# A change to a kernel

A Trainium2 kernel in Tile for eight cores. Each change is traced through the code before it is run; then its result is given, and at the end why.

## The inputs

From the reference program:

~~~python
D_MODEL = 1024
BATCH = 1
SEQ = 256
DEPTH = 2
N_MIXERS = 2
N_CONV_LAYERS = (DEPTH + 1) // 2
N_ATTN_LAYERS = DEPTH // 2
N_HEADS = 16
HEAD_DIM = D_MODEL // N_HEADS
MOBA_BLOCK = 256
MOBA_TOP_K = 3
Q_CHUNK = 64
CONV_WIDTH = 31
D_FF = 4 * D_MODEL
N_MOD = 6
EPS = 1e-6
kernel_name = "hybrid_conv_moba_adaln_trunk"
_drawn_inputs = setup_float32
def setup_float32(seed: int = 0) -> dict:
    key = jax.random.key(0)
    ks = iter(jax.random.split(key, 32))
    nrm = lambda shape, s: jax.random.normal(next(ks), shape, jnp.float32) * s
    D = D_MODEL
    return {
        "x": nrm((BATCH, SEQ, D), 1.0),
        "c": nrm((BATCH, D), 1.0),
        "ada_w": nrm((DEPTH, D, N_MOD * D), 0.5 * D ** -0.5),
        "ada_b": nrm((DEPTH, N_MOD * D), 0.02),
        "mix_norm_g": 1.0 + nrm((DEPTH, D), 0.1),
        "mlp_norm_g": 1.0 + nrm((DEPTH, D), 0.1),
        "conv_w_in": nrm((N_CONV_LAYERS, D, 2 * D), D ** -0.5),
        "conv_b_in": nrm((N_CONV_LAYERS, 2 * D), 0.02),
        "conv_dw": nrm((N_CONV_LAYERS, CONV_WIDTH, D), CONV_WIDTH ** -0.5),
        "conv_dw_b": nrm((N_CONV_LAYERS, D), 0.02),
        "conv_ln_g": 1.0 + nrm((N_CONV_LAYERS, D), 0.1),
        "conv_ln_b": nrm((N_CONV_LAYERS, D), 0.02),
        "conv_w_out": nrm((N_CONV_LAYERS, D, D), D ** -0.5),
        "conv_b_out": nrm((N_CONV_LAYERS, D), 0.02),
        "attn_w_qkv": nrm((N_ATTN_LAYERS, D, 3 * D), D ** -0.5),
        "attn_q_norm_g": 1.0 + nrm((N_ATTN_LAYERS, HEAD_DIM), 0.1),
        "attn_k_norm_g": 1.0 + nrm((N_ATTN_LAYERS, HEAD_DIM), 0.1),
        "attn_w_o": nrm((N_ATTN_LAYERS, D, D), D ** -0.5),
        "mlp_w1": nrm((DEPTH, D, D_FF), D ** -0.5),
        "mlp_w2": nrm((DEPTH, D_FF, D), D_FF ** -0.5),
    }
def setup_float32(seed=0):
    import zlib
    import numpy as np
    out = dict(_drawn_inputs(seed))
    spreads = {}
    factors = {'conv_b_in': 8.0,
     'conv_dw_b': 7.632,
     'conv_ln_b': 8.0,
     'conv_b_out': 8.0,
     'attn_q_norm_g': 8.0,
     'attn_k_norm_g': 6.435}
    for name, (base, spread) in spreads.items():
        noise = np.random.default_rng([zlib.crc32(name.encode()), seed]).standard_normal(out[name].shape)
        drawn = base * np.exp(spread * noise) if base else spread * noise
        out[name] = __import__('jax').numpy.asarray(drawn.astype(out[name].dtype))
    for name, factor in factors.items():
        out[name] = (out[name] * factor).astype(out[name].dtype)
    return out
def setup_inputs():
    return {k: jnp.asarray(v).astype(jnp.bfloat16) for k, v in setup_float32(0).items()}
~~~

## The kernel

This version passes the check below.

~~~python
import numpy as np
import ml_dtypes
import concourse.bass as bass
from concourse import mybir
from concourse.masks import make_identity
BF = mybir.dt.bfloat16
F32 = mybir.dt.float32
ALL = ("core_a", "core_b", "hbm")
A = mybir.ActivationFunctionType
OP = mybir.AluOpType
AX = mybir.AxisListType
ET = mybir.EngineType
G8 = [list(range(8))]
EPS = 1e-6
PIECES = ((0, 4), (4, 6), (6, 8))
def input_shard_spec():
    return {
        "c": (None, ALL),
        "ada_w": (None, ALL, None),
        "conv_dw": (None, None, ALL),
        "conv_dw_b": (None, ALL),
        "mlp_w1": (None, None, ALL),
        "mlp_w2": (None, ALL, None),
    }
def _alibi_rows():
    slopes = (2.0 ** (-8.0 * np.arange(1, 17) / 16)).astype(np.float32)
    full = slopes[:, None] * np.arange(256, dtype=np.float32)[None, :]
    parts, rest = [], full.copy()
    for _ in range(3):
        h = rest.astype(ml_dtypes.bfloat16)
        parts.append(h)
        rest = rest - h.astype(np.float32)
    rows = np.stack(parts, 0)
    return np.concatenate([rows[:, :, 0:128], rows], axis=2).reshape(3, 16 * 384)
def kernel(tc, ins, outs):
    nc = tc.nc
    P = 128
    with tc.sbuf_pool(name="sb", bufs=1) as sb, tc.psum_pool(name="psp", bufs=1) as psp:
        with tc.manual_schedule(engines={ET.SP, ET.PE, ET.DVE, ET.Activation, ET.Pool}):
            dst = {}
            def remote(name, shape, dt):
                dst[name] = sb.tile(shape, dt, name=name)
            for nme, n in (("maa", 16), ("mab", 24), ("mae", 8), ("maf", 16), ("mad", 24), ("mag", 8)):
                remote(nme, [P, 8, n], F32)
            for nme in ("ut", "ot"):
                remote(nme, [P, 8, 32], BF)
            for nme in "123":
                for i in range(2):
                    remote(f"hg{nme}{i}", [P, 4, 256], BF)
                remote("std" + nme, [P, 256], BF)
            remote("lnms", [P, 256], F32)
            remote("epsms", [P, 256], BF)
            for nme in "13":
                for i, (a, b) in enumerate(PIECES):
                    remote(f"rp{nme}{i}", [P, 8, 32 * (b - a)], BF)
            for i in range(3):
                remote(f"fin{i}", [P, 8, 256], BF)
            with tc.collective(replica_groups=G8, shared_outs=[t[:] for t in dst.values()], sems=len(dst)) as cc:
                _emit(tc, nc, ins, outs, sb, psp, P, dst, cc)
def _emit(tc, nc, ins, outs, sb, psp, P, dst, cc):
    V, S, T, G = nc.vector, nc.scalar, nc.tensor, nc.gpsimd
    def tile(shape, dt, name, tag=None):
        return sb.tile(shape, dt, name=name, tag=tag or name)
    cnt = [0]
    def psum(shape, dt, tag):
        cnt[0] += 1
        return psp.tile(shape, dt, tag=tag, name=f"{tag}_{cnt[0]}")
    free = list(cc.sems)
    def exchange(pieces):
        sent = []
        for d, s_, p, kind in pieces:
            sem = free.pop()
            sent.append((sem, cc.remote_dma_broadcast_einops(d, s_, remote_sem=sem, **{kind: p}), d))
        for sem, inc, d in sent:
            cc.wait_inc(sem, inc, acquire=[d])
    def gate(loads, ev):
        for ld in loads:
            tc.add_manual_dep(ld.ins, ev.ins.name, mybir.DependencyInfo(mybir.DependencyClass.Sync, mybir.DependencyReason.DATA), reason="pace loads")
    table = S.preload_act_table_set
    SILU, LNEXP, SIGM = "silu_and_others", "natural_log_exp_and_others", "sigmoid_and_others"
    adaw = tile([P, 2, 6144], BF, "adaw")
    def load_ada(l, j0, j1):
        return nc.sync.dma_start(out=adaw[:, l, j0 * P:j1 * P], in_=ins["ada_w"][l, :, j0 * P:j1 * P])
    load_ada(0, 0, 16)
    ct = tile([P, 1], BF, "ct")
    S.dma_start(out=ct[:], in_=ins["c"][0].rearrange("(p o) -> p o", o=1))
    table(SILU)
    va = tile([96, P], BF, "va")
    nc.sync.dma_start(out=va[:], in_=ins["ada_b"][:].rearrange("l (k p) -> (l k) p", p=P))
    vd = tile([31, P], BF, "vd")
    S.dma_start(out=vd[:], in_=ins["conv_dw"][0])
    vm = tile([17, P], BF, "vm")
    S.dma_start(out=vm[0:16, :], in_=ins["mix_norm_g"][:].rearrange("l (k p) -> (l k) p", p=P))
    xt = tile([P, 2, 1024], BF, "xt")
    for t in range(2):
        nc.sync.dma_start(out=xt[:, t, :], in_=ins["x"][0, t * P:(t + 1) * P, :])
    pid = nc.sync.partition_id()
    wci = tile([P, 8, 2, P], BF, "wci")
    def load_ci(q, h):
        src = ins["conv_w_in"][0].rearrange("(k p) (h n) -> p k h n", p=P, h=2)
        return nc.sync.dma_start(out=wci[:, 4 * q:4 * q + 4, h, :], in_=src[:, 4 * q:4 * q + 4, h, bass.ds(pid * 128, 128)])
    load_ci(0, 1)
    vi = tile([2, P], BF, "vi")
    nc.sync.dma_start(out=vi[:], in_=ins["conv_b_in"][0].rearrange("(h c) -> h c", h=2)[:, bass.ds(pid * 128, 128)])
    ident = tile([P, P], BF, "ident")
    make_identity(nc, ident[:])
    G.dma_start(out=vm[16:17, :], in_=ins["conv_dw_b"][:])
    vb = tile([48, P], BF, "vb")
    ones = tile([P, 256], BF, "ones")
    V.memset(ones[:], 1.0)
    plus8 = tile([P, 96], F32, "plus8")
    V.memset(plus8[:], 0.0)
    for c0 in (8, 32, 56, 80):
        V.memset(plus8[:, c0:c0 + 8], 0.125)
    onesm = tile([P, P], BF, "onesm")
    V.memset(onesm[:], 1.0 / 1024)
    bones = tile([P, P], BF, "bones")
    V.memset(bones[:], 0.0)
    V.memset(bones[0:64, 0:64], 1.0 / 64)
    V.memset(bones[64:128, 64:128], 1.0 / 64)
    epst = tile([P, 1], F32, "epst")
    V.memset(epst[:], EPS)
    lneps = tile([P, 1], F32, "lneps")
    V.memset(lneps[:], float(np.log(EPS)))
    esel = tile([P, P], BF, "esel")
    G.memset(esel[:], 0.0)
    G.memset(esel[0:1, :], 1.0)
    G.memset(esel[32:33, :], 1.0)
    upad = tile([P, 288], BF, "upad")
    V.memset(upad[:, 0:30], 0.0)
    V.memset(upad[:, 286:288], 0.0)
    dwc = tile([P, 32], BF, "dwc")
    V.memset(dwc[:, 31:32], 0.0)
    mst = tile([P, 32], BF, "mst")
    V.tensor_tensor(out=mst[:], in0=ident[:, 0:32], in1=ident[:, 32:64], op=OP.add)
    V.tensor_tensor(out=mst[:], in0=mst[:], in1=ident[:, 64:96], op=OP.add)
    V.tensor_tensor(out=mst[:], in0=mst[:], in1=ident[:, 96:128], op=OP.add)
    ones3 = tile([3, P], BF, "ones3")
    V.memset(ones3[:], 1.0)
    identf = tile([P, P], F32, "identf")
    V.tensor_copy(out=identf[:], in_=ident[:])
    pw = psum([P, 512], F32, "pW")
    def warm(n):
        for _ in range(n):
            T.matmul(pw[:, 0:256], lhsT=ones[:, 0:128], rhs=ones[:], start=True, stop=True)
    def rsqrt(out, in_):
        S.activation(out=out, in_=in_, func=A.Ln, bias=epst[0:in_.shape[0], :])
        return S.activation(out=out, in_=out, func=A.Exp, scale=-0.5)
    warm(12)
    cond = tile([P, 1], BF, "cond")
    S.activation(out=cond[:], in_=ct[:], func=A.Silu)
    table(LNEXP)
    pva = psum([P, 1024], BF, "pA")
    T.transpose(pva[:, 0:96], va[:], ident[0:96, 0:96])
    ab8 = tile([P, 96], F32, "ab8")
    V.scalar_tensor_tensor(out=ab8[:], in0=pva[:, 0:96], scalar=0.125, in1=plus8[:], op0=OP.mult, op1=OP.add)
    pvd = psum([P, 1024], BF, "pB")
    T.transpose(pvd[:, 0:31], vd[:], ident[0:31, 0:31])
    V.tensor_copy(out=dwc[:, 0:31], in_=pvd[:, 0:31])
    vmc = tile([P, 17], F32, "vmc")
    mixg = lambda l: vmc[:, l * 8:8 + l * 8]
    dwb = vmc[:, 16:17]
    dg = tile([P, 32, 32], BF, "dg")
    mods = tile([P, 96], F32, "mods")
    mod = lambda l, j: mods[:, l * 48 + j * 8:l * 48 + j * 8 + 8]
    mparts = {}
    def gemv(name, cols, tag):
        c0, c1 = cols
        n = c1 - c0
        pm = pw[:, 256:512] if tag is None else psum([P, 512], F32, tag)
        for i, c in enumerate(range(c0, c1)):
            l, j = c // 48, c % 48
            T.matmul(pm[:, i:i + 1], lhsT=adaw[:, l, j * P:(j + 1) * P], rhs=cond[:], start=True, stop=True)
        part = tile([P, n], F32, "mp" + name)
        ev = V.tensor_tensor(out=part[:], in0=pm[:, 0:n], in1=ab8[:, c0:c1], op=OP.add)
        allp = dst["ma" + name]
        mparts[name] = (allp, c0, n)
        return (allp[:], part[:], "R p f -> S p R f", "repeat"), ev
    def mods_sum(name):
        allp, c0, n = mparts[name]
        V.tensor_reduce(out=mods[:, c0:c0 + n], in_=allp[:].rearrange("p r f -> p f r"), axis=AX.X, op=OP.add)
    piece, ev = gemv("a", (0, 16), "pC")
    exchange([piece])
    lds = [load_ci(1, 1), load_ci(0, 0), load_ci(1, 0)]
    gate(lds[:1], ev)
    load_ada(0, 16, 40)
    xo = tile([32, 1024], BF, "xo")
    nc.sync.dma_start(out=xo[:], in_=ins["x"][0, bass.ds(pid * 32, 32), :])
    kb = tile([3, 768], BF, "kb")
    alibi_d = nc.inline_tensor(_alibi_rows(), name="alibi_rows")
    nc.sync.dma_start(out=kb[:], in_=alibi_d[:, bass.ds(pid * 768, 768)])
    wout = tile([P, 8, 1024], BF, "wout", "wo")
    def load_k(dst, src, q, n):
        return nc.sync.dma_start(out=dst[:, q * n:(q + 1) * n, :], in_=src.rearrange("(k p) n -> p k n", p=P)[:, q * n:(q + 1) * n, :])
    for q in range(2):
        load_k(wout, ins["conv_w_out"][0], q, 1)
    for q in range(2, 5):
        load_k(wout, ins["conv_w_out"][0], q, 1)
    cmask = tile([P, P], BF, "cmask")
    G.memset(cmask[:], 0.0)
    G.affine_select(out=cmask[:], in_=cmask[:], compare_op=OP.is_ge, fill=-1e30, base=0,
                    pattern=[[-1, P]], channel_multiplier=1)
    ptx = [psum([P, 4, 256], BF, "pD"), psum([P, 2, 256], BF, "pE"), psum([P, 2, 256], BF, "pG")]
    xT = lambda k: ptx[0][:, k, :] if k < 4 else ptx[k // 2 - 1][:, k % 2, :]
    pdw = psum([P, 32], F32, "pB")
    for g in range(4):
        for q in range(4):
            T.matmul(pdw[32 * q:32 * q + 32, 8 * g:8 * g + 8], lhsT=ident[:, 32 * g:32 * g + 32], rhs=dwc[:, q:32:4], start=True, stop=True, tile_position=(0, 32 * q))
    pvm = psum([P, 1024], BF, "pF")
    T.transpose(pvm[:, 0:17], vm[:], ident[0:17, 0:17])
    V.tensor_copy(out=vmc[:], in_=pvm[:, 0:17])
    dws = tile([P, 32], BF, "dws")
    V.tensor_copy(out=dws[:], in_=pdw[:])
    G.tensor_tensor(out=dg[:], in0=mst[:].unsqueeze(1).to_broadcast([P, 32, 32]), in1=dws[:].unsqueeze(2).to_broadcast([P, 32, 32]), op=OP.mult)
    kp = lambda nme: ins[nme][:].rearrange("l (k p) -> (l k) p", p=P)
    G.dma_start(out=vb[0:8, :], in_=kp("conv_ln_g"))
    G.dma_start(out=vb[8:16, :], in_=kp("conv_ln_b"))
    G.dma_start(out=vb[16:24, :], in_=kp("conv_b_out"))
    G.dma_start(out=vb[24:40, :], in_=kp("mlp_norm_g"))
    for i, nme in enumerate(("attn_q_norm_g", "attn_k_norm_g")):
        G.dma_start(out=vb[40 + i:41 + i, :].rearrange("o (h d) -> o h d", h=2), in_=ins[nme][:].unsqueeze(1).to_broadcast([1, 2, 64]))
    for t in range(2):
        for k in range(8):
            T.transpose(xT(k)[:, t * P:(t + 1) * P], xt[:, t, k * P:(k + 1) * P], ident[:])
    sq = tile([P, 3, 1024], BF, "sqx")
    ssx = tile([P, 3], F32, "ssx")
    rsx = tile([P, 2], F32, "rsx")
    S.activation(out=sq[:, 0, :], in_=xt[:, 0, :], func=A.Square, accum_out=ssx[:, 0:1])
    V.scalar_tensor_tensor(out=sq[:, 1, 0:512], in0=xt[:, 1, 512:1024], scalar=1.0, in1=xt[:, 1, 512:1024], op0=OP.mult, op1=OP.mult, accum_out=ssx[:, 2:3])
    S.activation(out=sq[:, 2, 0:512], in_=xt[:, 1, 0:512], func=A.Square, accum_out=ssx[:, 1:2])
    mods_sum("a")
    amul0 = tile([P, 8], F32, "amul0")
    V.tensor_tensor(out=amul0[:], in0=mod(0, 1), in1=mixg(0), op=OP.mult)
    shb0 = tile([P, 8], BF, "shb0")
    V.tensor_copy(out=shb0[:], in_=mod(0, 0))
    h0 = tile([P, 8, 256], BF, "h0")
    def evac0(k, eng):
        pt = xT(k)
        if eng is V:
            V.tensor_scalar(out=h0[:, k, :], in0=pt, scalar1=amul0[:, k:k + 1], scalar2=None, op0=OP.mult)
        else:
            S.activation(out=h0[:, k, :], in_=pt, func=A.Copy, scale=amul0[:, k:k + 1])
    evac0(0, V)
    V.tensor_tensor(out=ssx[:, 1:2], in0=ssx[:, 1:2], in1=ssx[:, 2:3], op=OP.add)
    rl_ = tile([P, 2], F32, "rlx")
    evac0(4, S)
    evac0(5, S)
    S.activation(out=rl_[:], in_=ssx[:, 0:2], func=A.Ln, bias=epst[:], scale=1.0 / 1024)
    S.activation(out=rsx[:], in_=rl_[:], func=A.Exp, scale=-0.5)
    table(SIGM)
    for k in (1, 2, 3, 6, 7):
        evac0(k, V)
    warm(2)
    pvi = psum([P, 1024], BF, "pA")
    T.transpose(pvi[:, 0:2], vi[:], ident[0:2, 0:2])
    pg = psum([P, 512], F32, "pF")
    prs = psum([P, 512], F32, "pC")
    for n, k in enumerate((0, 1, 2, 4, 5, 3, 6, 7)):
        if n == 6:
            for t in range(2):
                T.matmul(prs[:, t * P:(t + 1) * P], lhsT=rsx[:, t:t + 1].to_broadcast([P, P]), rhs=identf[:], start=True, stop=True)
        T.matmul(pg[:, 0:256], lhsT=wci[:, k, 1, :], rhs=h0[:, k, :], start=n == 0, stop=n == 7)
    pcs = [psum([P, 2], F32, "pD"), psum([P, 2], F32, "pE")]
    for h in (1, 0):
        for k in range(8):
            T.matmul(pcs[h][:, 0:1], lhsT=wci[:, k, h, :], rhs=shb0[:, k:k + 1], start=k == 0, stop=k == 7)
        if h == 1:
            pa = psum([P, 512], F32, "pG")
            for k in range(8):
                T.matmul(pa[:, 0:256], lhsT=wci[:, k, 0, :], rhs=h0[:, k, :], start=k == 0, stop=k == 7)
    bi = tile([P, 2], F32, "bi")
    V.tensor_copy(out=bi[:], in_=pvi[:, 0:2])
    cin = tile([P, 2], F32, "cin")
    V.tensor_tensor(out=cin[:, 1:2], in0=pcs[1][:, 0:1], in1=bi[:, 1:2], op=OP.add)
    rsb0 = tile([P, 256], F32, "rsb0")
    S.copy(out=rsb0[:], in_=prs[:, 0:256])
    gs = tile([P, 256], F32, "gs")
    V.tensor_tensor(out=gs[:], in0=pg[:, 0:256], in1=rsb0[:], op=OP.mult)
    sg = tile([P, 256], F32, "sg")
    S.activation(out=sg[:], in_=gs[:], func=A.Sigmoid, bias=cin[:, 1:2])
    table(LNEXP)
    as_ = tile([P, 256], F32, "as_")
    V.tensor_tensor(out=as_[:], in0=pa[:, 0:256], in1=rsb0[:], op=OP.mult)
    V.tensor_tensor(out=cin[:, 0:1], in0=pcs[0][:, 0:1], in1=bi[:, 0:1], op=OP.add)
    V.scalar_tensor_tensor(out=upad[:, 30:286], in0=as_[:], scalar=cin[:, 0:1], in1=sg[:], op0=OP.add, op1=OP.mult)
    u2 = tile([P, 256], BF, "u2")
    ut = dst["ut"]
    warm(3)
    ur = [tile([P, 284], BF, f"ur{g}") for g in range(4)]
    for g in range(4):
        pu = psum([P, 512], F32, ("pA", "pC", "pD", "pE")[g])
        for q in range(4):
            T.matmul(pu[32 * q:32 * q + 32, 0:284], lhsT=ident[:, 32 * g:32 * g + 32], rhs=upad[:, q:q + 284], start=True, stop=True, tile_position=(0, 32 * q))
        (S.copy if g % 2 == 0 else V.tensor_copy)(out=ur[g][:], in_=pu[:, 0:284])
    for hf in range(2):
        t0 = 128 * hf
        pc = psum([P, 512], F32, ("pF", "pG")[hf])
        for i in range(8):
            for g in range(4):
                T.matmul(pc[32 * g:32 * g + 32, 0:128], lhsT=dg[:, 8 * g + i, :], rhs=ur[g][:, 4 * i + t0:4 * i + t0 + 128], start=i == 0, stop=i == 7, tile_position=(0, 32 * g))
        if hf == 0:
            V.tensor_scalar(out=u2[:, 0:128], in0=pc[:, 0:128], scalar1=dwb, scalar2=None, op0=OP.add)
        else:
            evu = S.activation(out=u2[:, 128:256], in_=pc[:, 0:128], func=A.Identity, bias=dwb)
    piece, ev = gemv("b", (16, 40), "pC")
    exchange([(ut[:], u2[:].rearrange("p (s t) -> p s t", s=8), "R p S t -> S p R t", "rearrange"), piece])
    lds = [load_k(wout, ins["conv_w_out"][0], q, 1) for q in (5, 6, 7)]
    gate(lds[:1], evu)
    w1 = [tile([P, 8, 512], BF, "w1_0", "w1")]
    w2 = [tile([P, 4, 1024], BF, "w2_0", "w2")]
    [load_k(w1[0], ins["mlp_w1"][0], q, 4) for q in range(2)]
    bc = lambda ap, n=8: ap.unsqueeze(1).to_broadcast([P, n, 32])
    cb = lambda ap, n=8: ap.unsqueeze(2).to_broadcast([P, n, 32])
    usq = tile([P, 8, 32], BF, "usq")
    V.tensor_tensor(out=usq[:], in0=ut[:], in1=ut[:], op=OP.mult)
    pmean = psum([P, 512], F32, "pD")
    for k in range(8):
        T.matmul(pmean[:, 0:32], lhsT=onesm[:], rhs=ut[:, k, :], start=k == 0, stop=k == 7)
    psq = psum([P, 512], F32, "pE")
    for k in range(8):
        T.matmul(psq[:, 0:32], lhsT=onesm[:], rhs=usq[:, k, :], start=k == 0, stop=k == 7)
    pvb = psum([P, 1024], BF, "pA")
    T.transpose(pvb[:, 0:42], vb[0:42, :], ident[0:42, 0:42])
    pxo = psum([P, 8, 32], BF, "pB")
    for k in range(8):
        T.transpose(pxo[:, k, :], xo[:, k * P:(k + 1) * P], ident[0:32, 0:32])
    warm(16)
    msq = tile([P, 32], F32, "msq")
    S.activation(out=msq[:], in_=pmean[:, 0:32], func=A.Square)
    var = tile([P, 32], F32, "var")
    V.tensor_tensor(out=var[:], in0=psq[:, 0:32], in1=msq[:], op=OP.subtract)
    V.tensor_scalar(out=var[:], in0=var[:], scalar1=0.0, scalar2=None, op0=OP.max)
    d = tile([P, 8, 32], F32, "d")
    V.tensor_tensor(out=d[:], in0=ut[:], in1=bc(pmean[:, 0:32]), op=OP.subtract)
    vbc = tile([P, 42], F32, "vbc")
    V.tensor_copy(out=vbc[:], in_=pvb[:, 0:42])
    lng, lnb, bout = vbc[:, 0:8], vbc[:, 8:16], vbc[:, 16:24]
    mlpg = lambda l: vbc[:, 24 + l * 8:32 + l * 8]
    rln = tile([P, 32], F32, "rln")
    rsqrt(rln[:], var[:])
    table(SILU)
    V.tensor_tensor(out=d[:], in0=d[:], in1=cb(lng), op=OP.mult)
    z = tile([P, 8, 32], F32, "z")
    V.tensor_tensor(out=z[:], in0=d[:], in1=bc(rln[:]), op=OP.mult)
    V.tensor_tensor(out=z[:], in0=z[:], in1=cb(lnb), op=OP.add)
    xres = tile([P, 8, 32], F32, "xres")
    V.tensor_copy(out=xres[:], in_=pxo[:])
    qkg = tile([P, 1], F32, "qkg")
    V.scalar_tensor_tensor(out=qkg[:], in0=vbc[:, 40:41], scalar=0.125, in1=vbc[:, 41:42], op0=OP.mult, op1=OP.mult)
    vv = tile([P, 8, 32], BF, "vv")
    S.activation(out=vv[:], in_=z[:], func=A.Silu)
    table(LNEXP)
    def proj(w, rhs, xb, g1, amul, nm):
        g1A = tile([P, 8], F32, "g1A" + nm)
        V.tensor_tensor(out=g1A[:], in0=g1, in1=amul, op=OP.mult)
        xbA = tile([P, 8, 32], F32, "xbA" + nm)
        V.tensor_tensor(out=xbA[:], in0=xb[:], in1=cb(amul), op=OP.mult)
        py = [psum([P, 4, 32], F32, t) for t in ("pG", "pF")]
        xr = tile([P, 8, 32], F32, "x" + nm)
        xa = tile([P, 8, 32], BF, "xa" + nm)
        tmp = tile([P, 8, 32], F32, "tm" + nm)
        for i in range(2):
            for m in range(4 * i, 4 * i + 4):
                for k in range(8):
                    T.matmul(py[i][:, m % 4, :], lhsT=w[:, k, m * P:(m + 1) * P], rhs=rhs[:, k, :], start=k == 0, stop=k == 7)
        sl = [slice(0, 4), slice(4, 8)]
        for i, s in enumerate(sl):
            V.tensor_tensor(out=tmp[:, s, :], in0=py[i][:], in1=cb(g1A[:, s], 4), op=OP.mult)
            if i == 1:
                V.tensor_tensor(out=xr[:, sl[0], :], in0=py[0][:], in1=cb(g1[:, sl[0]], 4), op=OP.mult)
            ev = V.tensor_tensor(out=xa[:, s, :], in0=tmp[:, s, :], in1=xbA[:, s, :], op=OP.add)
        V.tensor_tensor(out=xr[:, sl[1], :], in0=py[1][:], in1=cb(g1[:, sl[1]], 4), op=OP.mult)
        for i, s in enumerate(sl):
            V.tensor_tensor(out=xr[:, s, :], in0=xr[:, s, :], in1=xb[:, s, :], op=OP.add)
        return xr, xa, ev
    def send(xr, xa, nm, tag, fill, log=None):
        s2 = tile([P, 8, 32], BF, "s2" + nm)
        for i in range(2):
            S.activation(out=s2[:, 4 * i:4 * i + 4, :], in_=xr[:, 4 * i:4 * i + 4, :], func=A.Square)
        fill()
        ps = psum([P, 512], F32, tag)
        for k in range(8):
            T.matmul(ps[:, 0:32], lhsT=onesm[:], rhs=s2[:, k, :], start=k == 0, stop=k == 7)
        ln = tile([P, 32], F32, "ln" + nm)
        S.activation(out=ln[:], in_=ps[:, 0:32], func=A.Ln, bias=epst[:])
        st = tile([P, 32], BF, "st" + nm)
        ev = S.activation(out=st[:], in_=ln[:], func=A.Exp, scale=0.5)
        hg = [dst[f"hg{nm}{i}"] for i in range(2)]
        std = dst["std" + nm]
        if log is not None:
            em = tile([P, 32], F32, "em")
            S.activation(out=em[:], in_=ln[:], func=A.Exp, bias=lneps[:])
            eb = tile([P, 32], BF, "eb")
            V.tensor_copy(out=eb[:], in_=em[:])
            ev = V.tensor_tensor(out=eb[32:64, :], in0=em[32:64, :], in1=eb[32:64, :], op=OP.subtract)
        rt = lambda t: t[:].rearrange("p (r t) -> p r t", r=8)
        exchange([(hg[i][:].rearrange("p k (r t) -> p k r t", r=8), xa[:, 4 * i:4 * i + 4, :], "R p k t -> S p k R t", "repeat") for i in range(2)]
                 + [(rt(std), st[:], "R p t -> S p R t", "repeat")]
                 + ([(rt(dst["epsms"]), eb[:], "R p t -> S p R t", "repeat"), (rt(log), ln[:], "R p t -> S p R t", "repeat")] if log is not None else []))
        if log is not None:
            return hg, std, ev, None, None
        ms = tile([P, 32], F32, "ms" + nm)
        V.tensor_scalar(out=ms[:], in0=ps[:, 0:32], scalar1=EPS, scalar2=None, op0=OP.add)
        inv = tile([P, 32], F32, "inv" + nm)
        V.reciprocal(out=inv[:], in_=ms[:])
        xm = tile([P, 8, 32], F32, "xm" + nm)
        V.tensor_tensor(out=xm[:], in0=xr[:], in1=bc(ms[:]), op=OP.mult)
        xh = tile([P, 2, 8, 32], BF, "xh" + nm)
        V.tensor_copy(out=xh[:, 0], in_=xm[:])
        V.tensor_tensor(out=xh[:, 1], in0=xm[:], in1=xh[:, 0], op=OP.subtract)
        return hg, std, ev, xh, inv
    def shift(sh, nm):
        shb = tile([P, 8], BF, "shb" + nm)
        V.tensor_copy(out=shb[:], in_=sh)
        return shb
    def shift_cols(pr_, shb, w, n, k0, k1):
        for k in range(k0, k1):
            for m in range(n):
                T.matmul(pr_[:, m:m + 1], lhsT=w(k, m), rhs=shb[:, k:k + 1], start=k == 0 and m == 0, stop=k == 7 and m == n - 1)
    def diag(pr_, n, nm):
        dm = tile([P, n, P], BF, "dm" + nm)
        V.tensor_tensor(out=dm[:], in0=ident[:].unsqueeze(1).to_broadcast([P, n, P]), in1=pr_[:, 0:n].unsqueeze(2).to_broadcast([P, n, P]), op=OP.mult)
        return dm
    def mlp_up(l, hg, std, shb, psh, nm, mid):
        pms = [psum([P, 512], F32, t) for t in ("pA", "pB", "pE", "pF")]
        hid = [tile([P, 256], BF, f"hid{nm}{m}") for m in range(4)]
        rl = [tile([P, 256], BF, f"rl{nm}{m}") for m in range(4)]
        for kh in range(2):
            for m in range(4):
                for k in range(4):
                    T.matmul(pms[m][:, 0:256], lhsT=w1[l][:, kh * 4 + k, m * P:(m + 1) * P], rhs=hg[kh][:, k, :], start=kh == 0 and k == 0, stop=False)
                if kh == 1:
                    T.matmul(pms[m][:, 0:256], lhsT=dm[:, m, :], rhs=std[:], start=False, stop=True)
            if kh == 0:
                shift_cols(psh, shb, lambda k, m: w1[l][:, k, m * P:(m + 1) * P], 4, 4, 8)
                dm = diag(psh, 4, nm)
                mid()
        for m in range(4):
            if m % 2 == 0:
                S.activation(out=rl[m][:], in_=pms[m][:, 0:256], func=A.Relu)
            else:
                V.tensor_scalar(out=rl[m][:], in0=pms[m][:, 0:256], scalar1=0.0, scalar2=None, op0=OP.max)
            V.tensor_tensor(out=hid[m][:], in0=rl[m][:], in1=rl[m][:], op=OP.mult)
        return hid
    def mlp_down(l, hid, nm, xm, during, between, half):
        g2 = mod(l, 5)
        hp = [tile([P, 8, b - a, 32], BF, f"hp{nm}{i}") for i, (a, b) in enumerate(PIECES)]
        po = [psum([P, 512], F32, t) for t in ("pC", "pD", "pG", "pA", "pB", "pE", "pF")]
        po.append(psum([P, 512], F32, "pC"))
        slot = lambda m: po[m][:, 0:256]
        def evac(m):
            i = [i for i, (a, b) in enumerate(PIECES) if a <= m < b][0]
            src = slot(m).rearrange("p (s t) -> p s t", s=8)
            dst = hp[i][:, :, m - PIECES[i][0], :]
            if m % 2 == 0:
                return S.activation(out=dst, in_=src, func=A.Copy, scale=g2[:, m:m + 1])
            return V.tensor_scalar(out=dst, in0=src, scalar1=g2[:, m:m + 1], scalar2=None, op0=OP.mult)
        extra, evs = [], []
        for ms_ in ((0, 1), (2,), (3,), (4,), (5,), (6,), (7,)):
            for k in range(4):
                for m in ms_:
                    T.matmul(slot(m), lhsT=w2[l][:, k, m * P:(m + 1) * P], rhs=hid[k][:], start=k == 0, stop=k == 3)
            for m in ms_:
                evs.append(evac(m))
            if 3 in ms_:
                extra = during()
        rp = [dst[f"rp{nm}{i}"] for i in range(3)]
        exchange(extra + [(rp[i][:], hp[i][:].rearrange("p s m t -> p s (m t)"), "R p S f -> S p R f", "rearrange") for i in range(3)])
        prs_ = []
        for i, (a, b) in enumerate(PIECES):
            prs_.append(psum([P, b - a, 32], F32, ("pD", "pB", "pA")[i]))
            for h in range(2):
                T.matmul(prs_[i][:].rearrange("p m t -> p (m t)"), lhsT=ident[:], rhs=xm[:, h, a:b, :].rearrange("p m t -> p (m t)"), start=h == 0, stop=False)
        for i, (a, b) in enumerate(PIECES):
            for r in range(8):
                T.matmul(prs_[i][:].rearrange("p m t -> p (m t)"), lhsT=ident[:], rhs=rp[i][:, r, :], start=False, stop=r == 7)
            half(i, slice(a, b), prs_[i])
            between(i)
        return evs
    mods_sum("b")
    amul1 = tile([P, 8], F32, "amul1")
    V.tensor_tensor(out=amul1[:], in0=mod(0, 4), in1=mlpg(0), op=OP.mult)
    shb1 = shift(mod(0, 3), "1")
    gb = tile([P, 8], F32, "gb")
    V.tensor_tensor(out=gb[:], in0=mod(0, 2), in1=bout, op=OP.mult)
    xb = tile([P, 8, 32], F32, "xb")
    V.tensor_tensor(out=xb[:], in0=xres[:], in1=cb(gb[:]), op=OP.add)
    x1, xa1, ev = proj(wout, vv, xb, mod(0, 2), amul1[:], "1")
    lds = [load_ada(0, 40, 48), load_k(w2[0], ins["mlp_w2"][0], 0, 2)]
    gate(lds[:1], ev)
    psh1 = psum([P, 512], F32, "pC")
    def fill1():
        warm(8)
        shift_cols(psh1, shb1, lambda k, m: w1[0][:, k, m * P:(m + 1) * P], 4, 0, 4)
        warm(1)
    hg1, std1, ev, xm1, inv1 = send(x1, xa1, "1", "pD", fill1)
    wqkv = tile([P, 8, 3, P], BF, "wqkv")
    def load_qkv(h, k0=0, k1=8):
        src = ins["attn_w_qkv"][0, :, bass.ds(pid * 128 + h * 1024, 128)].rearrange("(k p) n -> p k n", p=P)
        return nc.sync.dma_start(out=wqkv[:, k0:k1, h, :], in_=src[:, k0:k1, :])
    lds = [load_k(w2[0], ins["mlp_w2"][0], 1, 2)]
    gate(lds[:1], ev)
    def mid1():
        piece, ev = gemv("e", (40, 48), None)
        lds = [load_ada(1, 0, 16), load_qkv(0), load_qkv(1)]
        gate(lds[:1], ev)
        exchange([piece])
    hid = mlp_up(0, hg1, std1, shb1, psh1, "1", mid1)
    mods_sum("e")
    amul2 = tile([P, 8], F32, "amul2")
    shb2 = tile([P, 8], BF, "shb2")
    inva = tile([P, 8, 32], F32, "inva")
    x2 = tile([P, 8, 32], F32, "x2")
    xa2 = tile([P, 8, 32], BF, "xa2")
    def during2():
        piece, ev = gemv("f", (48, 64), None)
        return [piece]
    psc = []
    evh = {}
    def between2(i):
        if i == 1:
            psc.extend(psum([P, 512], F32, t) for t in ("pF", "pG"))
            for i in range(2):
                T.matmul(psc[i][:, 0:256], lhsT=ones3[:], rhs=kb[:, i * 384 + 128:(i + 1) * 384], start=True, stop=False)
                T.matmul(psc[i][:, 128:256], lhsT=ident[:], rhs=cmask[:], start=False, stop=False)
    def half2(i, s, pr):
        n = s.stop - s.start
        if i == 0:
            mods_sum("f")
            V.tensor_tensor(out=amul2[:], in0=mod(1, 1), in1=mixg(1), op=OP.mult)
            V.tensor_tensor(out=inva[:], in0=bc(inv1[:]), in1=cb(amul2[:]), op=OP.mult)
        evh[i] = V.tensor_tensor(out=xa2[:, s, :], in0=pr[:], in1=inva[:, s, :], op=OP.mult)
        V.tensor_tensor(out=x2[:, s, :], in0=pr[:], in1=bc(inv1[:], n), op=OP.mult)
        if i == 0:
            V.tensor_copy(out=shb2[:], in_=mod(1, 0))
    mlp_down(0, hid, "1", xm1, during2, between2, half2)
    gate([load_qkv(2, 0, 4)], evh[2])
    dmqk = []
    def fill2():
        psh2 = psum([P, 512], F32, "pE")
        shift_cols(psh2, shb2, lambda k, m: wqkv[:, k, m, :], 2, 0, 8)
        dmqk.append(diag(psh2, 2, "2"))
        warm(4)
    hg2, std2, ev, _, _ = send(x2, xa2, "2", "pC", fill2, log=dst["lnms"])
    wo = tile([P, 8, 1024], BF, "wo", "wo")
    lds = [load_qkv(2, 4, 8)] + [load_ada(1, j, j + 8) for j in (16, 24, 32)] + [load_k(wo, ins["attn_w_o"][0], q, 1) for q in range(8)]
    gate(lds[:1], ev)
    w1.append(tile([P, 8, 512], BF, "w1_1", "w1"))
    w2.append(tile([P, 4, 1024], BF, "w2_1", "w2"))
    epsb = dst["epsms"]
    pqk = [psum([P, 512], F32, t) for t in ("pA", "pB", "pC")]
    pss = [psum([P, 512], F32, t) for t in ("pD", "pE")]
    sqk = [tile([P, 256], BF, f"sqk{h}") for h in range(2)]
    qk = [tile([P, 256], BF, f"qk{h}") for h in range(2)]
    rqk = [tile([P, 256], F32, f"rqk{h}") for h in range(2)]
    vch = tile([P, 256], BF, "vch")
    vt = tile([P, 256], BF, "vt")
    def up(h, kh):
        for k in range(4):
            T.matmul(pqk[h][:, 0:256], lhsT=wqkv[:, kh * 4 + k, h, :], rhs=hg2[kh][:, k, :], start=kh == 0 and k == 0, stop=False)
    def up_shift(h, dm):
        T.matmul(pqk[h][:, 0:256], lhsT=dm, rhs=std2[:], start=False, stop=True)
    up(0, 0)
    up(1, 0)
    up(0, 1)
    up_shift(0, dmqk[0][:, 0, :])
    up(1, 1)
    up_shift(1, dmqk[0][:, 1, :])
    up(2, 0)
    for h in range(2):
        T.matmul(pss[h][:, 0:256], lhsT=esel[:], rhs=epsb[:], start=True, stop=False)
    for h in range(2):
        S.activation(out=sqk[h][:], in_=pqk[h][:, 0:256], func=A.Square)
        T.matmul(pss[h][:, 0:256], lhsT=bones[:], rhs=sqk[h][:], start=False, stop=True)
    pshv = pw[:, 256:512]
    shift_cols(pshv, shb2, lambda k, m: wqkv[:, k, 2, :], 1, 0, 8)
    dmv = diag(pshv, 1, "v")
    up(2, 1)
    up_shift(2, dmv[:, 0, :])
    for h in range(2):
        S.activation(out=rqk[h][:], in_=pss[h][:, 0:256], func=A.Ln)
    for h in range(2):
        S.activation(out=rqk[h][:], in_=rqk[h][:], func=A.Exp, scale=-0.5)
    rsb2 = tile([P, 256], F32, "rsb2")
    S.activation(out=rsb2[:], in_=dst["lnms"][:], func=A.Exp, scale=-0.5)
    V.scalar_tensor_tensor(out=qk[0][:], in0=pqk[0][:, 0:256], scalar=qkg[:], in1=rqk[0][:], op0=OP.mult, op1=OP.mult)
    V.tensor_tensor(out=qk[1][:], in0=pqk[1][:, 0:256], in1=rqk[1][:], op=OP.mult)
    V.tensor_tensor(out=vch[:], in0=pqk[2][:, 0:256], in1=rsb2[:], op=OP.mult)
    pss0 = [psum([P, P], F32, t) for t in ("pA", "pB")]
    for i in range(2):
        T.matmul(pss0[i][:], lhsT=ones3[:], rhs=kb[:, i * 384:i * 384 + 128], start=True, stop=False)
        T.matmul(pss0[i][:], lhsT=ident[:], rhs=cmask[:], start=False, stop=False)
    hd = lambda i: slice(64 * i, 64 * i + 64)
    for i in range(2):
        T.matmul(psc[i][:, 0:256], lhsT=qk[0][hd(i), 128:256], rhs=qk[1][hd(i), :], start=False, stop=True)
    for i in range(2):
        T.matmul(pss0[i][:], lhsT=qk[0][hd(i), 0:128], rhs=qk[1][hd(i), 0:128], start=False, stop=True)
    pvt = psum([P, 1024], BF, "pC")
    for t in range(2):
        T.transpose(pvt[:, t * P:(t + 1) * P], vch[:, t * P:(t + 1) * P], ident[:])
    nmx = [tile([P, 1], F32, f"nmx{j}") for j in range(4)]
    sm = [tile([P, 1], F32, f"sm{j}") for j in range(4)]
    rsm = [tile([P, 1], F32, f"rsm{j}") for j in range(4)]
    work = [(0, 256), (1, 256), (0, 128), (1, 128)]
    pb = [tile([P, n], BF, f"pb{j}") for j, (_, n) in enumerate(work)]
    pbn = [tile([P, n], BF, f"pbn{j}") for j, (_, n) in enumerate(work)]
    ptt = [tile([P, n], BF, f"ptt{j}") for j, (_, n) in enumerate(work)]
    scores = [psc[0][:, 0:256], psc[1][:, 0:256], pss0[0][:], pss0[1][:]]
    pt = [psum([P, 1024], BF, t) for t in ("pD", "pE", "pF", "pG")]
    def rowmax(j):
        return V.tensor_reduce(out=nmx[j][:], in_=scores[j], axis=AX.X, op=OP.max, negate=True)
    def normalise(j):
        V.reciprocal(out=rsm[j][:], in_=sm[j][:])
        V.tensor_scalar(out=pbn[j][:], in0=pb[j][:], scalar1=rsm[j][:], scalar2=None, op0=OP.mult)
        for b0 in range(0, work[j][1], P):
            T.transpose(pt[j][:, b0:b0 + P], pbn[j][:, b0:b0 + P], ident[:])
    for j in range(4):
        evm = rowmax(j)
        S.activation(out=pb[j][:], in_=scores[j], func=A.Exp, bias=nmx[j][:], accum_out=sm[j][:])
    V.tensor_copy(out=vt[:], in_=pvt[:, 0:256])
    piece, evd = gemv("d", (64, 88), None)
    exchange([piece])
    for j in range(4):
        normalise(j)
    S.copy(out=ptt[0][:], in_=pt[0][:, 0:256])
    S.copy(out=ptt[1][:], in_=pt[1][:, 0:256])
    V.tensor_copy(out=ptt[2][:], in_=pt[2][:, 0:128])
    V.tensor_copy(out=ptt[3][:], in_=pt[3][:, 0:128])
    vs = lambda t, i: vt[:, t * 128 + 64 * i:t * 128 + 64 * i + 64]
    po = [psum([P, 512], F32, t) for t in ("pA", "pB")]
    for i in range(2):
        T.matmul(po[0][hd(i), 0:128], lhsT=vs(0, i), rhs=ptt[i][:, 0:128], start=True, stop=False)
        T.matmul(po[0][hd(i), 0:128], lhsT=vs(1, i), rhs=ptt[i][:, 128:256], start=False, stop=True)
    for i in range(2):
        T.matmul(po[1][hd(i), 0:128], lhsT=vs(0, i), rhs=ptt[2 + i][:], start=True, stop=True)
    ob = tile([P, 256], BF, "ob")
    S.copy(out=ob[:, 128:256], in_=po[0][:, 0:128])
    ev = V.tensor_copy(out=ob[:, 0:128], in_=po[1][:, 0:128])
    ot = dst["ot"]
    exchange([(ot[:], ob[:].rearrange("p (s t) -> p s t", s=8), "R p S t -> S p R t", "rearrange")])
    mods_sum("d")
    shb3 = shift(mod(1, 3), "3")
    amul3 = tile([P, 8], F32, "amul3")
    V.tensor_tensor(out=amul3[:], in0=mod(1, 4), in1=mlpg(1), op=OP.mult)
    warm(6)
    lds = [load_k(w1[1], ins["mlp_w1"][1], q, 2) for q in range(4)]
    gate(lds[:1], evm)
    gate(lds[1:], ev)
    x3, xa3, evx = proj(wo, ot, x2, mod(1, 2), amul3[:], "3")
    psh3 = psum([P, 512], F32, "pC")
    def fill3():
        warm(4)
        shift_cols(psh3, shb3, lambda k, m: w1[1][:, k, m * P:(m + 1) * P], 4, 0, 4)
        warm(3)
    hg3, std3, ev, xm3, inv3 = send(x3, xa3, "3", "pD", fill3)
    lds = [load_ada(1, 40, 48)] + [load_k(w2[1], ins["mlp_w2"][1], q, 2) for q in range(2)]
    gate(lds[:1], evx)
    gate(lds[1:2], ev)
    def mid3():
        piece, ev = gemv("g", (88, 96), None)
        exchange([piece])
    hid = mlp_up(1, hg3, std3, shb3, psh3, "3", mid3)
    mods_sum("g")
    x4 = tile([P, 8, 32], BF, "x4")
    fo = tile([P, 2, P], BF, "fo")
    PART = (slice(0, 64), slice(64, 96), slice(96, 128))
    def half4(i, s, pr):
        V.tensor_tensor(out=x4[:, s, :], in0=pr[:], in1=bc(inv3[:], s.stop - s.start), op=OP.mult)
    def rows(i):
        s = slice(*PIECES[i])
        pf = psum([P, 2, P], BF, ("pF", "pG", "pE")[i])
        for k in range(s.start, s.stop):
            g, j = k // 2, k % 2
            T.transpose(pf[32 * g:32 * g + 32, j, :], x4[:, k, :], ident[:], tile_position=(0, 32 * g))
        V.tensor_copy(out=fo[PART[i]], in_=pf[PART[i]])
    mlp_down(1, hid, "3", xm3, lambda: [], lambda i: [[], [0, 1], [2]][i] and [rows(j) for j in [[], [0, 1], [2]][i]], half4)
    fin = [dst[f"fin{i}"] for i in range(3)]
    ov = outs[0][0].rearrange("(r t) (g f) -> g t r f", t=32, g=4)
    exchange([(fin[i][PART[i]], fo[PART[i]].rearrange("p j c -> p (j c)"), "R p f -> S p R f", "repeat") for i in range(3)])
    for g in range(4):
        (nc.sync if g % 2 == 0 else nc.scalar).dma_start(out=ov[g], in_=fin[max(0, g - 1)][32 * g:32 * g + 32])
~~~

## The check

Each version is built for the chip and then run in the instruction-level simulator with its race detector on. The run must end, and the outputs must be finite and agree with the reference within bounds. A version can fail by a data race, a semaphore race, a deadlock, NaN or inf, wrong values, a read of memory that it has not written, or a refusal by the build. The simulator fills memory that was never written with NaN and refuses most reads of bytes that still belong to an earlier tile. Tile gives a tile its slot at its first write; tiles of one tag take their slots in the order in which the code first writes them, while other ready work may be reordered; a deadlock over slots is found when the kernel is built. The race detector takes semaphore waits and drains, with what follows from them, as order. Queue order serves between TensorE's matmuls and transposes, except in the row-tile case below; on another engine it does not order a compute instruction's write after an earlier compute instruction's read, whatever the distance. It also counts as data races, when nothing orders them, two engines on one PSUM bank and 32-partition quadrant, reads included; two matmuls from different row tiles of one tiling mode into one bank and quadrant; and two Pool instructions in which different Q7 cores both read or both write the same 16 partitions, the cores being counted from each operand's start partition. A wait on an engine's compute instruction covers its earlier compute instructions. Most reads of SBUF or PSUM bytes last written under another tensor's name are refused, padding included.

## Change 1, to the kernel above

~~~diff
--- before.py
+++ after.py
@@ -384,7 +384,7 @@
         ln = tile([P, 32], F32, "ln" + nm)
         S.activation(out=ln[:], in_=ps[:, 0:32], func=A.Ln, bias=epst[:])
         st = tile([P, 32], BF, "st" + nm)
-        ev = S.activation(out=st[:], in_=ln[:], func=A.Exp, scale=0.5)
+        evst = ev = S.activation(out=st[:], in_=ln[:], func=A.Exp, scale=0.5)
         hg = [dst[f"hg{nm}{i}"] for i in range(2)]
         std = dst["std" + nm]
         if log is not None:
@@ -398,7 +398,7 @@
                  + [(rt(std), st[:], "R p t -> S p R t", "repeat")]
                  + ([(rt(dst["epsms"]), eb[:], "R p t -> S p R t", "repeat"), (rt(log), ln[:], "R p t -> S p R t", "repeat")] if log is not None else []))
         if log is not None:
-            return hg, std, ev, None, None
+            return hg, std, ev, evst
         ms = tile([P, 32], F32, "ms" + nm)
         V.tensor_scalar(out=ms[:], in0=ps[:, 0:32], scalar1=EPS, scalar2=None, op0=OP.add)
         inv = tile([P, 32], F32, "inv" + nm)
@@ -429,11 +429,12 @@
             for m in range(4):
                 for k in range(4):
                     T.matmul(pms[m][:, 0:256], lhsT=w1[l][:, kh * 4 + k, m * P:(m + 1) * P], rhs=hg[kh][:, k, :], start=kh == 0 and k == 0, stop=False)
+                if kh == 0 and m == 1:
+                    shift_cols(psh, shb, lambda k, m: w1[l][:, k, m * P:(m + 1) * P], 4, 4, 8)
+                    dm = diag(psh, 4, nm)
                 if kh == 1:
                     T.matmul(pms[m][:, 0:256], lhsT=dm[:, m, :], rhs=std[:], start=False, stop=True)
             if kh == 0:
-                shift_cols(psh, shb, lambda k, m: w1[l][:, k, m * P:(m + 1) * P], 4, 4, 8)
-                dm = diag(psh, 4, nm)
                 mid()
         for m in range(4):
             if m % 2 == 0:
@@ -442,7 +443,7 @@
                 V.tensor_scalar(out=rl[m][:], in0=pms[m][:, 0:256], scalar1=0.0, scalar2=None, op0=OP.max)
             V.tensor_tensor(out=hid[m][:], in0=rl[m][:], in1=rl[m][:], op=OP.mult)
         return hid
-    def mlp_down(l, hid, nm, xm, during, between, half):
+    def mlp_down(l, hid, nm, xm, during, pre, between, half):
         g2 = mod(l, 5)
         hp = [tile([P, 8, b - a, 32], BF, f"hp{nm}{i}") for i, (a, b) in enumerate(PIECES)]
         po = [psum([P, 512], F32, t) for t in ("pC", "pD", "pG", "pA", "pB", "pE", "pF")]
@@ -460,6 +461,8 @@
             for k in range(4):
                 for m in ms_:
                     T.matmul(slot(m), lhsT=w2[l][:, k, m * P:(m + 1) * P], rhs=hid[k][:], start=k == 0, stop=k == 3)
+            if 7 in ms_:
+                pre()
             for m in ms_:
                 evs.append(evac(m))
             if 3 in ms_:
@@ -514,7 +517,12 @@
     xa2 = tile([P, 8, 32], BF, "xa2")
     def during2():
         piece, ev = gemv("f", (48, 64), None)
-        return [piece]
+        exchange([piece])
+        return []
+    def pre2():
+        mods_sum("f")
+        V.tensor_tensor(out=amul2[:], in0=mod(1, 1), in1=mixg(1), op=OP.mult)
+        V.tensor_copy(out=shb2[:], in_=mod(1, 0))
     psc = []
     evh = {}
     def between2(i):
@@ -526,25 +534,26 @@
     def half2(i, s, pr):
         n = s.stop - s.start
         if i == 0:
-            mods_sum("f")
-            V.tensor_tensor(out=amul2[:], in0=mod(1, 1), in1=mixg(1), op=OP.mult)
             V.tensor_tensor(out=inva[:], in0=bc(inv1[:]), in1=cb(amul2[:]), op=OP.mult)
         evh[i] = V.tensor_tensor(out=xa2[:, s, :], in0=pr[:], in1=inva[:, s, :], op=OP.mult)
         V.tensor_tensor(out=x2[:, s, :], in0=pr[:], in1=bc(inv1[:], n), op=OP.mult)
-        if i == 0:
-            V.tensor_copy(out=shb2[:], in_=mod(1, 0))
-    mlp_down(0, hid, "1", xm1, during2, between2, half2)
-    gate([load_qkv(2, 0, 4)], evh[2])
+    evs = mlp_down(0, hid, "1", xm1, during2, pre2, between2, half2)
+    for ld, ev in ((load_ada(1, 16, 20), evs[3]), (load_qkv(2, 0, 4), evs[5]), (load_qkv(2, 4, 8), evh[0]), (load_ada(1, 20, 28), evh[2])):
+        gate([ld], ev)
     dmqk = []
     def fill2():
         psh2 = psum([P, 512], F32, "pE")
         shift_cols(psh2, shb2, lambda k, m: wqkv[:, k, m, :], 2, 0, 8)
         dmqk.append(diag(psh2, 2, "2"))
         warm(4)
-    hg2, std2, ev, _, _ = send(x2, xa2, "2", "pC", fill2, log=dst["lnms"])
+    hg2, std2, ev, evst = send(x2, xa2, "2", "pC", fill2, log=dst["lnms"])
     wo = tile([P, 8, 1024], BF, "wo", "wo")
-    lds = [load_qkv(2, 4, 8)] + [load_ada(1, j, j + 8) for j in (16, 24, 32)] + [load_k(wo, ins["attn_w_o"][0], q, 1) for q in range(8)]
-    gate(lds[:1], ev)
+    lds = [load_ada(1, 28, 32), load_ada(1, 32, 40)]
+    gate(lds[:1], evst)
+    gate(lds[1:], ev)
+    lds += [load_k(wo, ins["attn_w_o"][0], q, 1) for q in range(8)]
+    for i in range(4, len(lds)):
+        gate([lds[i]], lds[i - 3])
     w1.append(tile([P, 8, 512], BF, "w1_1", "w1"))
     w2.append(tile([P, 4, 1024], BF, "w2_1", "w2"))
     epsb = dst["epsms"]
@@ -644,7 +653,6 @@
     V.tensor_tensor(out=amul3[:], in0=mod(1, 4), in1=mlpg(1), op=OP.mult)
     warm(6)
     lds = [load_k(w1[1], ins["mlp_w1"][1], q, 2) for q in range(4)]
-    gate(lds[:1], evm)
     gate(lds[1:], ev)
     x3, xa3, evx = proj(wo, ot, x2, mod(1, 2), amul3[:], "3")
     psh3 = psum([P, 512], F32, "pC")
@@ -673,7 +681,7 @@
             g, j = k // 2, k % 2
             T.transpose(pf[32 * g:32 * g + 32, j, :], x4[:, k, :], ident[:], tile_position=(0, 32 * g))
         V.tensor_copy(out=fo[PART[i]], in_=pf[PART[i]])
-    mlp_down(1, hid, "3", xm3, lambda: [], lambda i: [[], [0, 1], [2]][i] and [rows(j) for j in [[], [0, 1], [2]][i]], half4)
+    mlp_down(1, hid, "3", xm3, lambda: [], lambda: None, lambda i: [[], [0, 1], [2]][i] and [rows(j) for j in [[], [0, 1], [2]][i]], half4)
     fin = [dst[f"fin{i}"] for i in range(3)]
     ov = outs[0][0].rearrange("(r t) (g f) -> g t r f", t=32, g=4)
     exchange([(fin[i][PART[i]], fo[PART[i]].rearrange("p j c -> p (j c)"), "R p f -> S p R f", "repeat") for i in range(3)])
~~~

### Trace

1. Hunks in order.
 - `send`: names the `st` activation `evst`; the log path returns four values instead of five.
 - `mlp_up`: the second half of `shift_cols` (bank of tag pC, columns 0:4) and `diag` move from after the kh=0 loop to after m==1 in it.
 - `mlp_down`: new parameter `pre`, called after the m=7 matmuls and before `evac(7)`.
 - `during2`: exchanges piece f itself (`maf`, one semaphore) and returns `[]`.
 - `pre2`: takes over `mods_sum("f")`, `amul2` and `shb2` from `half2`.
 - Loads: `adaw` layer 1 columns and `wqkv` thirds are re-split and re-gated; `wo` loads 2..7 are gated on earlier DMAs.
 - The `evm` gate on the first `w1[1]` load is removed; the second `mlp_down` call gains `lambda: None`.

2. Unpacking and arity. The log call is `hg2, std2, ev, evst = send(..., log=...)`, against `return hg, std, ev, evst`: four and four. Calls "1" and "3" still reach the last return with five values. In the log branch `ev` is rebound to the `eb` subtraction while `evst` keeps the activation. `mlp_down(l, hid, nm, xm, during, pre, between, half)` takes eight arguments; both calls give eight, and `evs` is now kept from the first.

3. `mlp_up`, kh=0. TensorE order is now: m=0 (pA, four matmuls), m=1 (pB, four), `shift_cols` k=4..7 × m=0..3 (16 matmuls into pC), then m=2 (pE) and m=3 (pF). Does the lambda's `m` disturb the loop variable? It is the lambda's own parameter, and `shift_cols` has its own locals, so the loop's m stays 1. Does the pC group keep its bits? Its only `start` is at k==0 and m==0, which runs in `fill1`/`fill3` (k 0..3). Column m=1 at k=0 then finds its bit clear and overwrites; later k add. The matmuls between go to pA and pB, whose `start` clears only their own 2 KiB bank, by the Trainium skill's PSUM page. `stop` comes at k=7, m=3, as before.

4. `dm` is defined during kh=0 and first used at kh=1, m=0, so the Python name is bound. `diag` makes VectorE read pC while TensorE writes pE and pF: different banks. The next TensorE write to pC is `po[0]`, a new tile of that tag, which needs the release of `psh` after its reader `diag`. Could `diag` wait on something that TensorE does only later? It reads `ident` and `psh`, both complete by then. The operands w1[l][:, 4:8] come from loads issued earlier: layer 0's two loads precede, and layer 1's are gated on `ev`, the `ob` copy, which precedes `proj` 3. No cycle.

5. `during2`. Semaphore count: the old call popped f first and then three rp pieces, since it was `extra + [...]`. The new code pops f, then three: the same four, in the same order, so `sems=len(dst)` still suffices and none is shared. Can waiting for f before sending rp deadlock across cores? Sending f needs `part`, which needs the `gemv` over `adaw[:, 1, 0:2048]` (loaded in `mid1`), `cond` and `ab8`. None needs an rp piece. Every core therefore sends f without waiting on a peer's rp, and every f wait is met even if one queue holds both sends and waits.

6. `pre2` in VectorE order: evac(1), evac(3), the f `part` add, evac(5), then `mods_sum("f")`, `amul2`, `shb2`, evac(7). The sum waits for `maf`, whose `wait_inc(..., acquire=[d])` is emitted at m=3, before the read at m=7; it does not read unwritten bytes. VectorE stalling there delays evac(7), hence rp piece 2, but f needed only the earlier `part`. TensorE's m=7 matmuls use `po[7]`, second holder of pC, freed by evac(0) on ScalarE, before the stall. No circle forms.

7. Does `mods_sum("f")` overwrite anything being read? It writes mods[:, 48:64]; the evacuations read `g2 = mod(0, 5)`, columns 40:48. Disjoint. `mod(1,1)` is 56:64 and `mod(1,0)` is 48:56, both inside the sum's output. `amul2` is written before `inva` reads it in `half2(0)`; `shb2` is written before `fill2` reads it. Both tiles are declared above. `mixg(1)` is vmc[:, 8:16], written long before. Same-engine dependences here are between tracked tiles, so Tile adds their waits.

8. Load coverage. `adaw` layer 1: 16–20, 20–28, 28–32, 32–40. `gemv("d", (64, 88))` reads j 16..39: covered with no gap. `wqkv` third 2: k 0–4 and 4–8, both before `up(2, ...)` and the `pshv` shift. Do these writes hit something still being read? `gemv` f reads j 0..15 of layer 1 only, and e reads layer 0; both are disjoint.

9. Gate order. `evs` holds eight entries in order of m, so `evs[3]` and `evs[5]` are evac(3) and evac(5) on VectorE; `evh[0]` and `evh[2]` are set by `half2`. All are emitted before the loads. The four loads on the SP queue wait on events up to `evh[2]`, which needs the rp exchange. If remote sends also used SP, they would stand earlier in the program; the deciding lines are not shown, but the emission order puts each gate after its cause. Next, `lds[0]` waits on `evst` and `lds[1]` on `ev`.

10. The list has ten entries: two `ada`, eight `wo`. The loop i=4..9 gates lds[4] on lds[1], a middle lds[6] on lds[3], and lds[9] on lds[6]. Each dependence points backward on one queue, so there is no cycle. A DMA as the event: `dma_start` results already have `.ins` used as `ld.ins`, so the attribute exists. The wait is for a DMA's completion, the ordering the Trainium skill's DMA page names for two DMAs. lds[2] and lds[3] carry no pacing gate; the `wo` slot still needs `wout`'s release, that is `proj` 1's matmuls, long finished.

11. Removed gate `gate(lds[:1], evm)`. It was a pace dependence; what protects the slot? `w1_1` shares tag "w1" with `w1_0`, whose last readers are the layer 0 `mlp_up` matmuls, and the first write at q=0 takes the slot only after that release. Loads q=1..3 write other slices and keep `ev`. `evm` is still assigned and simply unused.

12. Arithmetic is unchanged: the same products, sums and dtypes, in moved places; no tile is added. The riskiest new access is VectorE's read of `maf` in `pre2` ahead of evac(7); it is closed by `exchange([piece])` in `during2` at m=3, whose sends need nothing from m=7. No fault remains; the remaining doubt is builder handling of a Sync dependence on a DMA. The forecast is that it passes.

Verdict before the run: it passes the check (chance of passing: 88 in 100).

### Result

The version passed the check.

## Why change 1 passed

A near version read memory that it had not written, or went out of bounds:

~~~text
concourse.bass_interp.WorkerFailure: Worker process crashed during simulation: 1 (exit code 1), 2 (exit code 1), 4 (exit code 1), 5 (exit code 1), 7 (exit code 1)
Worker 1 raised RuntimeError: Attempt to read data for sbuf tensor maf_105 (id: 9) accessed memory that's uninitialized
(The other workers' errors are in this exception's `raised`, and on stderr.)
~~~

From that version to this one:

~~~diff
--- before.py
+++ after.py
@@ -518,5 +518,6 @@
     def during2():
         piece, ev = gemv("f", (48, 64), None)
-        return [piece]
+        exchange([piece])
+        return []
     def pre2():
         mods_sum("f")
~~~

The change moves `mods_sum("f")` from `half2`, which ran after the exchange in `mlp_down`, to `pre2`, called at `if 7 in ms_:` inside the matmul loop. That sum reads all of `maf`, which peers fill by remote push. By default `cc.wait_inc` executes nothing; it makes this core's later reads and writes of the `acquire=` buffers wait for the count. So the call must be emitted before the read.

In this version `during2` calls `exchange([piece])` at m=3, so `cc.wait_inc(sem, inc, acquire=[d])` on `maf` precedes the read at m=7. The send needs only `part`, never an rp piece, so the wait is always met.

The near version kept `return [piece]`. Its exchange was then emitted in `exchange(extra + ...)` after the loop, behind `pre2`, so no wait covered the read. The simulator reported that `maf_105` was read while uninitialized. The lines that differ are exactly the early exchange and the empty return.

In the kernel before the change the same read stood in `half2`, which `mlp_down` calls after its exchange; that order protected it. The rule comes from the tools' source, and the message agrees with it.

On a chip. No chip run of this version is shown, and a pass in the simulator leaves that open.

The trace in hindsight. The forecast was right. Step 6 decided it: the `wait_inc` on `maf` is emitted at m=3, before the read at m=7, and step 5 showed that sending f needs nothing from rp. Recounted: f and three rp pieces still take four semaphores; the sum writes mods columns 48:64 while `g2` reads 40:48; `lds` has ten entries and the loop gates 4 to 9. Two details are wrong, without harm. Step 1 says that `wqkv` thirds are re-split, but the halves `load_qkv(2, 0, 4)` and `load_qkv(2, 4, 8)` stood before the change, and only their gates and places moved. Step 3 says that the matmuls between the two halves of `shift_cols` go to pA and pB, but `warm` into pW and the `ps` group into pD also stand there; each is another bank, so the pC bits are kept all the same. Step 5's conditional about waits sitting on a queue is settled by the fact that `wait_inc` holds no engine. Step 9 left the queue of the remote sends open, and step 12 left open a Sync dependence on a DMA; the pass shows that the build accepts such gates and that the run ends.

To carry over. When a read of a remotely filled buffer is moved earlier, check that the `wait_inc` naming that buffer in `acquire=` is still emitted before the read, since it covers only later accesses. Then check that the send needs nothing that itself waits on that count.
